# Two-layer hybrid attention and state-space decode step with paged caches

A Trainium2 kernel in Tile, and a series of changes to it. Each change is traced through the code, then its result is given.

The kernel runs two layers over 264 token columns, 256 of one prompt and 8 samples, with the features on the 128 partitions. The fp32 operands of most large matmuls are split into a rounded high part and a remainder, and `gemm8` adds three products per plane in PSUM. Generators such as `ada` and `compress` are drawn a step at a time between the steps of the main loops, so that their loads and matmuls fill gaps. Tiles come from tagged slots in a permanent pool, in phase pools opened by `begin` and closed by `end`, and in eight PSUM banks shared by the tags `at`, `mm`, `fl` and `o`. Semaphores and slot waits follow from the accesses to each tile, and `tc.keep_in_program_order` additionally fixes chosen instructions in code order.

## The inputs

The reference program's inputs, by name, type and shape:

~~~text
x_prompt: float32 [1, 256, 1024]
x_sample: float32 [8, 1, 1024]
cache_cmp_k: float32 [2, 80, 128, 2, 64]
cache_cmp_v: float32 [2, 80, 128, 2, 64]
cache_slc_k: float32 [2, 80, 128, 2, 64]
cache_slc_v: float32 [2, 80, 128, 2, 64]
state_win_k: float32 [2, 8, 512, 2, 64]
state_win_v: float32 [2, 8, 512, 2, 64]
state_ssm: float32 [2, 8, 8, 64, 64]
state_ssm_conv: float32 [2, 8, 3, 768]
state_ffn_conv: float32 [2, 8, 2, 2816]
page_table: int32 [8, 8]
c_prompt: float32 [1, 1024]
c_sample: float32 [8, 1024]
ada_w: float32 [2, 1024, 6144]
ada_b: float32 [2, 6144]
norm1_g: float32 [2, 1024]
norm2_g: float32 [2, 1024]
w_in: float32 [2, 1024, 2592]
cmpk_w1: float32 [2, 32, 64, 128]
cmpk_b1: float32 [2, 128]
cmpk_w2: float32 [2, 128, 64]
cmpv_w1: float32 [2, 32, 64, 128]
cmpv_b1: float32 [2, 128]
cmpv_w2: float32 [2, 128, 64]
ssm_conv_w: float32 [2, 4, 768]
ssm_conv_b: float32 [2, 768]
dt_bias: float32 [2, 8]
a_log: float32 [2, 8]
d_skip: float32 [2, 8]
ssm_norm_g: float32 [2, 512]
w_out: float32 [2, 1024, 1024]
ffn_w_up: float32 [2, 1024, 5632]
ffn_conv_w: float32 [2, 3, 2816]
ffn_conv_b: float32 [2, 2816]
ffn_w_down: float32 [2, 2816, 1024]
final_g: float32 [1024]
~~~

## The kernel

This version passes the check below. Parts that the changes do not touch are left out, as marked.

~~~python
from contextlib import ExitStack
import numpy as np
import concourse.bass as bass
import concourse.tile as tile
from concourse import mybir
from concourse._compat import with_exitstack
F32 = mybir.dt.float32
F32R = mybir.dt.float32r
I32 = mybir.dt.int32
AF = mybir.ActivationFunctionType
OP = mybir.AluOpType
AX = mybir.AxisListType
ET = mybir.EngineType
NL = 2
D = 1024
TP = 256
NS = 8
T = TP + NS
KC = 8
NFF = 22
PAST = 1024
NPG = 8
NPOOL = 80
NCMP = 63
EPS = 1e-6
TINY = 1.1754943508222875e-38
GELU_C = 0.7978845608028654
CONST_W = {}
from itertools import chain
ADA_BUFS = {"cmp": 3, "att": 2, "ffn": 4}
def _const_array():
    parts = []
    def add(name, a):
        a = np.asarray(a, np.float32)
        b = np.zeros((128, a.shape[1]), np.float32)
        b[:a.shape[0]] = a
        CONST_W[name] = (sum(x.shape[1] for x in parts), b.shape[1])
        parts.append(b)
    i = np.arange(128)
    slopes = 2.0 ** -(np.arange(8) + 1.0)
    r = i
    c4, rr = r // 32, r % 32
    live = rr < 16
    sp, h = rr // 8, rr % 8
    g = h // 4
    smp = 2 * c4 + sp
    slope = np.where(live, slopes[h], 0.0)
    add("ident", np.eye(128))
    add("one", np.ones((128, 1)))
    tri = (i[:, None] <= i[None, :])
    add("tri", tri)
    add("tneg", np.where(tri, 0.0, -1e30))
    same = (smp[:, None] == smp[None, :]) & (g[:, None] == g[None, :]) & live[:, None] & live[None, :]
    add("two", np.eye(2).reshape(1, 4).repeat(128, 0))
    add("same", same)
    q, k = i[:, None], i[None, :]
    diag = np.where(q >= k, q - k, 1e30)
    add("dist", np.concatenate([diag, 128.0 + q - k, diag], 1))
    n = np.arange(NCMP)
    add("cbias", -slope[:, None] * (PAST - (16 * n + 31))[None])
    n = np.arange(15)
    pb = np.zeros((128, 8, 2, 15))
    pm = np.zeros((128, 2, 15))
    for qt in range(2):
        dd = (qt * 128 + i)[:, None] - (16 * n + 31)[None]
        pm[:, qt] = dd >= 0
        for hh in range(8):
            pb[:, hh, qt] = np.where(dd >= 0, -slopes[hh] * dd, -1e30)
    add("pbias", pb.reshape(128, 240))
    add("pmask", pm.reshape(128, 30))
    add("slope", slope[:, None])
    hm = np.zeros((128, 3, 8))
    hm[i, :, h] = live[:, None]
    add("hmask", hm.reshape(128, 24))
    gcol = np.arange(128) // 64
    gm = (g[:, None] == gcol[None]) & live[:, None]
    add("gmask", gm)
    add("rmask", np.stack([live & (sp == s) for s in range(2)], 1))
    sel = np.zeros((8, 128))
    sel[smp[live], i[live]] = 1.0
    add("sels", sel)
    ov_n, ov_j = np.arange(NCMP), np.arange(16)
    add("overlap", (16 * ov_n[:, None] < 64 * ov_j[None] + 64) & (16 * ov_n[:, None] + 32 > 64 * ov_j[None]))
    add("sum4", np.tile(np.eye(32), (4, 1)))
    add("iota", np.broadcast_to(np.arange(16.0), (128, 16)))
    return np.concatenate(parts, 1)
CONSTS = _const_array()
@with_exitstack
def decode_step(ctx, tc, I, O):
    nc = tc.nc
    pinned = set()
    class Pinned:
        def __init__(self, name, engine):
            self.name, self.engine = name, engine
        def __getattr__(self, op):
            f = getattr(self.engine, op)
            def emit(*a, **k):
                ins = f(*a, **k)
                if self.name in pinned:
                    tc.keep_in_program_order(ins)
                return ins
            return emit
    V, S, G, PE = [Pinned(*z) for z in (("DVE", nc.vector), ("ACT", nc.scalar), ("POOL", nc.gpsimd), ("PE", nc.tensor))]
    P = ctx.enter_context(tc.tile_pool(name="sb", bufs=1))
    PS = ctx.enter_context(tc.tile_pool(name="ps", bufs=1, space=bass.MemoryType.PSUM))
# ... lines 106 to 108 left out
    def begin(name):
        c = tc.tile_pool(name=name, bufs=1, reuse_waits="tile")
        pools.append(c.__enter__())
        pools_names.append(name)
        return c
    def end(c):
        pools.pop()
        pools_names.pop()
        c.__exit__(None, None, None)
    def sb(shape, tag, bufs=1, dt=F32, pool=None):
        uid[0] += 1
        return (pool or P).tile([128] + list(shape), dt, tag=tag, bufs=bufs, name=f"{tag}_{uid[0]}")
    def ps(tag, bufs):
        uid[0] += 1
        return PS.tile([128, 512], F32, tag=tag, bufs=bufs, name=f"ps{tag}_{uid[0]}")
    def at():
        return ps("at", BANKS[0])
    def mm():
        return ps("mm", BANKS[1])
    def sx():
        return ps("at", BANKS[0])
    def fl():
        return ps("fl", 1)
    def s1(n=288):
        return sb([n], "s1", 6)
    def ph(shape, tag, bufs=1, dt=F32):
        return sb(shape, tag, bufs, dt, pools[-1])
    def small(shape, bufs=1, tag=None):
        return sb(shape, tag, bufs, F32, pools[-1])
# ... lines 138 to 140 left out
    K = {n: cst[:, o:o + w] for n, (o, w) in CONST_W.items()}
    ident, ones = K["ident"], K["one"].to_broadcast([128, 128])
    pt = P.tile([1, NS * NPG], I32, name="pt", tag="pt")
# ... lines 144 to 153 left out
    G.memset(qz, 0.0)
    def split(src, hi, lo):
        S.activation(hi, src, AF.Copy)
        V.tensor_tensor(lo, src, hi.bitcast(F32), op=OP.subtract)
    def wsplit(src):
# ... lines 159 to 161 left out
        return hi, lo
    def gemm8(out, w, a, a0=0, first=True, last=True, n=KC):
        whi, wlo = w
        ahi, alo = a
        for k in range(n):
            PE.matmul(out, whi[:, k, :], ahi[:, a0 + k, :], start=first and k == 0, stop=False)
            PE.matmul(out, whi[:, k, :], alo[:, a0 + k, :], start=False, stop=False)
            PE.matmul(out, wlo[:, k, :], ahi[:, a0 + k, :], start=False, stop=last and k == n - 1)
    def together(calls):
        for n, (out, w, a, start, stop) in enumerate(calls):
            if n == 0:
                PE.matmul(out, w, a, start=start, stop=stop)
                continue
            with tc.high_priority():
                tc.keep_in_program_order(PE.matmul(out, w, a, start=start, stop=stop))
# ... lines 177 to 184 left out
    G.memset(rows, 1.0)
    def inv_roots(acc, n, scale):
        V.tensor_copy(rows[:n, :T], acc)
        o = at()
        for c in range(3):
            PE.matmul(o[:, n * c:n * c + n], rows[:n, 128 * c:128 * c + 128], ident[:n, :n], start=True, stop=True)
        m, y, t, ti = [sb([6], f"rs{i}")[:, :3 * n] for i in range(4)]
        V.tensor_scalar(m, o[:, :3 * n], scale, EPS, op0=OP.mult, op1=OP.add)
        rsqrt(m, y, t, ti)
        out = []
        for i in range(n):
            o = mm()[:, :T]
            for c in range(3):
                w = min(128, T - 128 * c)
                PE.matmul(o[:, 128 * c:128 * c + w], y[:w, n * c + i:n * c + i + 1].to_broadcast([w, 128]), ident[:w, :w],
                          start=True, stop=True)
            out.append(o)
        return out
    SUMS = []
    def square(k):
        sq = s1()[:, :T]
        S.activation(sq, x[:, k, :], AF.Square)
        if k == 0:
            SUMS.append(rows[:, :T])
            G.tensor_copy(SUMS[-1], sq)
        elif k < KC - 1:
            G.tensor_tensor(SUMS[-1], SUMS[-1], sq, op=OP.add)
        else:
            acc = at()[:1, :T]
            PE.matmul(acc, K["one"], SUMS[-1], start=True, stop=False)
            PE.matmul(acc, K["one"], sq, start=False, stop=True)
            SUMS[-1] = acc
    def norm(a, sh, hi, lo):
        rs, = inv_roots(SUMS[-1], 1, 1.0 / D)
        ts = sb([KC, NS], "ts", 1)
        V.tensor_tensor(ts, x[:, :, TP:], a[:, :, 1:9], op=OP.mult)
        V.tensor_tensor(ts, ts, rs[:, TP:].unsqueeze(1).to_broadcast([128, KC, NS]), op=OP.mult)
        V.tensor_tensor(ts, ts, sh[:, :, 1:9], op=OP.add)
        S.activation(hi[:, :, TP:], ts, AF.Copy)
        V.tensor_tensor(lo[:, :, TP:], ts, hi[:, :, TP:].bitcast(F32), op=OP.subtract)
        for k in range(KC):
            t = s1()[:, :TP]
            V.scalar_tensor_tensor(t, x[:, k, :TP], a[:, k, 0:1], rs[:, :TP], op0=OP.mult, op1=OP.mult)
            S.activation(hi[:, k, :TP], t, AF.Identity, bias=sh[:, k, 0:1])
            V.scalar_tensor_tensor(lo[:, k, :TP], t, sh[:, k, 0:1], hi[:, k, :TP].bitcast(F32), op0=OP.add,
                                   op1=OP.subtract)
    def residual(m, out, gate):
        V.scalar_tensor_tensor(x[:, m, :TP], out[:, :TP], gate[:, m, 0:1], x[:, m, :TP], op0=OP.mult, op1=OP.add)
        t = sb([NS], "rt", 2)
        V.tensor_tensor(t, out[:, TP:T], gate[:, m, 1:9], op=OP.mult)
        V.tensor_tensor(x[:, m, TP:], x[:, m, TP:], t, op=OP.add)
    def wtile(src):
        t = sb([KC, 128], "st", WB[2])
        load(t, src)
        return t
    def load_pages(dst, src, s, a0, n, p0=0, pn=NPG):
        _, ids = nc.values_load_multi_w_load_instructions(
            pt[0:1, s * NPG + p0:s * NPG + p0 + pn], engines=[ET.SP], min_val=0, max_val=NPOOL - 1,
            skip_runtime_bounds_check_because="page ids of the pool")
        for i, v in enumerate(ids):
            load(dst[:, i], src[bass.ds(v, 1), :, a0:a0 + n, :].rearrange("o p a f -> (o p) a f"))
    MOD = {}
    def run(gen):
        for _ in gen:
            pass
    def ada(l, js, wide=0):
        if l not in MOD:
            MOD[l] = sb([48, 9], "mod", 2)
            b = sb([48], "adab", 2)
            load(b, I["adab"][l])
            MOD[l, "b"] = b
        for j in js:
            acc = fl()[:, :256]
            for kk in range(0, KC, 2):
                two = []
                if wide:
                    t = ph([2, 4, 256], "cpg", wide)
                    two = [(kk, t[:, 0]), (kk + 1, t[:, 1])]
                for k in (kk, kk + 1):
                    name = pools_names[-1]
                    if not wide:
                        t = sb([4, 256], "ada", ADA_BUFS[name[:3]], F32, pools[-2] if name == "attn1" else pools[-1])
                        two.append((k, t))
                    load(two[k - kk][1], I["ada"][l, j, k])
                together([(acc[32 * g:32 * g + 32, :], cs[:, k, :], t[:, g, :], k == 1, k == KC - 2)
                          for k, t in reversed(two) for g in range(4)])
                yield
            m = sb([256], "adam", 1)
            S.activation(m, acc, AF.Copy)
            tr = fl()
            for i in range(2):
                PE.transpose(tr[:, i * 128:(i + 1) * 128], m[:, i * 128:(i + 1) * 128], ident)
            V.tensor_tensor(MOD[l][:, 8 * j:8 * j + 8, :].rearrange("p (g i) m -> p g i m", g=4),
                            tr[:, :256].rearrange("p (i g m) -> p g i m", i=2, g=4)[:, :, :, 0:9],
                            MOD[l, "b"][:, 8 * j:8 * j + 8].rearrange("p (g i) -> p g i", g=4)
                            .unsqueeze(3).to_broadcast([128, 4, 2, 9]), op=OP.add)
    def gain(l, j, ng):
        a = sb([KC, 9], "gain", 2)
        V.scalar_tensor_tensor(a, MOD[l][:, 8 * j:8 * j + 8, :], 1.0, ng.unsqueeze(2).to_broadcast([128, KC, 9]),
                               op0=OP.add, op1=OP.mult)
        return a
    PAR = {}
    def params(l):
        w = I["par"].shape[2]
        t = sb([w], "par", 2)
        load(t, I["par"][l])
        o = 0
        p = {}
        for name, shape in PAR_SHAPES:
            n = int(np.prod(shape))
            v = t[:, o:o + n]
            o += n
            p[name] = v if len(shape) == 1 else v.rearrange(
                {2: "p (a b) -> p a b", 3: "p (a b c) -> p a b c"}[len(shape)],
                **dict(zip("ab", shape[:-1])))
        h = sb([6 * 5 + NFF * 4], "halfw", 2)
        V.tensor_scalar(h[:, :30], t[:, PAR_OFF["convw"]:PAR_OFF["convw"] + 30], 0.5, None, op0=OP.mult)
        V.tensor_scalar(h[:, 30:], t[:, PAR_OFF["ffnw"]:PAR_OFF["ffnw"] + NFF * 4], 0.5, None, op0=OP.mult)
        p["convh"] = h[:, :30].rearrange("p (a b) -> p a b", a=6)
        p["ffnh"] = h[:, 30:].rearrange("p (a b) -> p a b", a=NFF)
        w2 = sb([2, 64], "w2h", 2)
        V.tensor_scalar(w2, p["cw2"], 0.5, None, op0=OP.mult)
        p["w2h"] = w2
        PAR[l] = p
# ... lines 309 to 317 left out
    CMP = {}
    def compress(l, both, bufs):
# ... lines 320 to 323 left out
        W = {}
        def weights(kv):
# ... lines 326 to 330 left out
            W[kv] = (whi, wlo)
        def pages(s, kv, n):
            t = ph([NPG, 2 if both else 1, 128], "cpg", bufs)
            load_pages(t[:, :, :n], I["cmpc"][l], s, kv, n)
            return t
        def unit(kv, sp, raws):
            whi, wlo = W[kv]
            acc = ps("o", 1)
            o = acc[:, :252].rearrange("p (s n) -> p s n", s=2)
            first = True
            for jh in range(2):
                chi = sb([4, 2, 128], "whi", WB[0], F32R)
                clo = sb([4, 2, 128], "wlo", WB[1], F32R)
                for s in range(2):
                    src = raws[s].rearrange("p a (j m) -> p j a m", j=8)[:, jh * 4:jh * 4 + 4]
                    dhi, dlo = [z[:, :, s, :].rearrange("p j (q m) -> p j q m", q=NPG) for z in (chi, clo)]
                    S.activation(dhi, src, AF.Copy)
                    V.tensor_tensor(dlo, src, dhi.bitcast(F32), op=OP.subtract)
                for j in range(4):
                    for ab in range(2):
                        jj = ab * 8 + jh * 4 + j
                        a0 = 2 * ab
                        for w, d in ((whi, chi), (whi, clo), (wlo, chi)):
                            PE.matmul(o, w[:, jj, :], d[:, j, :, a0:a0 + 126], start=first,
                                      stop=(jh == 1 and j == 3 and ab == 1 and w is wlo))
                            first = False
            hid = ph([2, 126], "hid", 2)
            S.activation(hid, o, AF.Identity, bias=p["cb1"][:, kv:kv + 1])
            gelu2(hid.rearrange("p s n -> p (s n)"), 252)
            return kv, sp, hid
        def second(kv, sp, hid):
            hv = hid.rearrange("p s (n g) -> p g s n", g=2)
            o = sx()
            if kv == 0:
                for g in range(2):
                    PE.matmul(o[64 * g:64 * g + 64, :126].rearrange("p (s n) -> p s n", s=2), p["w2h"][:, 0, :],
                              hv[:, g], start=True, stop=True)
                S.activation(kc[:, 2 * sp:2 * sp + 2, :], o[:, :126].rearrange("p (s n) -> p s n", s=2), AF.Copy)
                return
            for s in range(2):
                for g in range(2):
                    PE.matmul(o[:NCMP, s * 128 + g * 64:s * 128 + g * 64 + 64], hv[:, g, s], p["w2h"][:, 1, :],
                              start=True, stop=True)
            S.activation(vc[:NCMP, 2 * sp:2 * sp + 2, :], o[:NCMP, :256].rearrange("p (s n) -> p s n", s=2), AF.Copy)
        late = None
        order = [(kv, sp) for sp in range(4) for kv in range(2)] if both else [(kv, sp) for kv in range(2) for sp in range(4)]
        for kv, sp in order:
            if kv not in W:
                weights(kv)
            if not both:
                raws = [pages(s, kv, 1)[:, :, 0, :] for s in (2 * sp, 2 * sp + 1)]
            elif kv == 0:
                pair = [pages(s, 0, 2) for s in (2 * sp, 2 * sp + 1)]
            if both:
                raws = [r[:, :, kv, :] for r in pair]
            new = unit(kv, sp, raws)
            if late:
                second(*late)
            late = new
            yield
        second(*late)
    def mtile(src, h, out=None):
        out = mm() if out is None else out
        gemm8(out[:, :T], wsplit(wtile(src)), h)
        return out
    def layer(l, A, pa, early, done, side, fill):
        p = PAR[l]
        def pha(shape, tag, bufs=1, dt=F32):
            return sb(shape, tag, bufs, dt, A)
        mod = MOD[l]
        hhi = sb([KC, T], "hhi", 1, F32R)
        hlo = sb([KC, T], "hlo", 1, F32R)
        norm(gain(l, 1, p["ng1"]), mod[:, 0:8, :], hhi, hlo)
        h = (hhi, hlo)
        for _ in range(GAP[l]):
            next(side, None)
        pb = begin(f"attn{l}") if early is None else None
        def slot(tag, shape, dt=F32):
            return sb(shape, tag, dict(whi=WB[0], wlo=WB[1], st=WB[2])[tag], dt)
        order = (0, 2, 4, 6, 1, 3, 5, 7)
        ring = []
        def fetch():
            n = len(ring)
            i, s = n // NS, order[n % NS]
            if i > 2:
                return
            t = ph([1024], "page", PAGES)
            if i == 2:
                load(t, I["wst"][l, s])
                store(O["wst"][l, s], t)
                v = t.rearrange("p (a c f) -> p a c f", a=2, c=4)
                ring.append((v[:, 0], v[:, 1]))
            else:
                v = t.rearrange("p (c a f) -> p c a f", a=2, c=4)
                load_pages(v, I["slcc"][l], s, 0, 2, 4 * i, 4)
                ring.append((v[:, :, 0, :], v[:, :, 1, :]))
        first = iter(()) if early is None else early()
        w = sb([KC, 32], "st", WB[2])
        load(w, I["wgd"][l])
        o = mm()
        for k4 in range(0, KC, 4):
            for n in range(2):
                for c in range(4):
                    PE.matmul(o[32 * c:32 * c + 32, :T], w[:, k4 + c, :], h[n][:, k4 + c, :].bitcast(F32),
                              start=k4 == 0 and n == 0, stop=k4 > 0 and n == 1)
        S.activation(rows[:, :T], o[:, :T], AF.Copy)
        gdp = at()
        gdv = gdp[:, :96].rearrange("p (t c) -> p t c", t=3)
        for t in range(3):
            PE.matmul(gdv[:, t, :], rows[:, t * 128:(t + 1) * 128], K["sum4"], start=True, stop=True)
        gates = pha([3, 24], "gates", 1)
        S.activation(gates, gdv[:, :, :24], AF.Exp, scale=-1.0)
# ... lines 443 to 461 left out
        dta = pha([3, 8], "dta", 1)
        V.scalar_tensor_tensor(dta, dt, -1.0, ea.unsqueeze(1).to_broadcast([128, 3, 8]), op0=OP.mult, op1=OP.mult)
        cst_in = pha([6, 32], "cstin", 1)
        load(cst_in, I["convst"][l])
        cout = pha([6, 35], "cout", 1)
        xc = pha([6, 288], "xc", 1)
        for m in range(6):
            if m % SX == 0:
                next(side, None)
            for _ in range(EARLY):
                next(first, None)
            o = mtile(I["win"][l, 10 + m], h)
            r = sb([291], "xr", 2)
            G.memset(r[:, 0:3], 0.0)
            G.tensor_copy(r[:, 259:291], cst_in[:, m, :])
            S.activation(r[:, 3:259], o[:, :TP], AF.Copy)
            S.activation(r[:, 262:291:4], o[:, TP:T], AF.Copy)
            G.tensor_copy(cout[:, m, :], r[:, 256:291])
            a = sb([288], "xa", 2)
            S.activation(a, r[:, 0:288], AF.Identity, scale=p["convh"][:, m, 0:1], bias=p["convh"][:, m, 4:5])
            for k in range(1, 4):
                V.scalar_tensor_tensor(a, r[:, k:k + 288], p["convh"][:, m, k:k + 1], a, op0=OP.mult, op1=OP.add)
            t = s1()
            S.activation(t, a, AF.Tanh)
            V.scalar_tensor_tensor(xc[:, m, :], t, 1.0, a, op0=OP.add, op1=OP.mult)
        store(O["conv"][l], cout)
        zz = pha([4, T], "zz", 1)
        def gating():
            for m in range(4):
# ... lines 491 to 493 left out
                yield
                gemm8(o[:, :T], [z[:, 4:] for z in spare], h, 4, first=False, n=4)
                t = s1()[:, :T]
                S.activation(t, o[:, :T], AF.Tanh, scale=0.5)
                V.scalar_tensor_tensor(zz[:, m, :], t, 1.0, o[:, :T], op0=OP.add, op1=OP.mult)
                yield
            outs.append(sb([KC, T], "hhi", 1, F32R))
            outs.append(sb([KC, T], "hlo", 1, F32R))
        q = pha([4, T], "q", 1)
        kv = pha([6, T], "kv", 1)
        for m in list(range(4, 10)) + list(range(4)):
            if m % SQ == 0:
                next(side, None)
            for _ in range(EARLY):
                next(first, None)
            if pb is not None and len(ring) < PAGES:
                fetch()
            o = mtile(I["win"][l, m], h)
            if m < 4:
                S.activation(q[:, m, :], o[:, :T], AF.Copy, scale=0.125)
            else:
                S.activation(kv[:, m - 4, :], o[:, :T], AF.Copy)
        store(O["kv"][l], kv)
        vt = pha([2, 2, 128], "vt", 1)
        vn = pha([2, 128], "vn", 1)
        for b, m in ((0, 3), (1, 5)):
            o = at()
            for t in range(2):
                PE.transpose(o[:, t * 128:(t + 1) * 128], kv[:, m, t * 128:(t + 1) * 128], ident)
            PE.transpose(o[:8, 256:384], kv[:, m, TP:], ident)
            S.activation(vt[:, b], o[:, :256].rearrange("p (t f) -> p t f", t=2), AF.Copy)
            S.activation(vn[:8, b], o[:8, 256:384], AF.Copy)
        run(first)
        run(side)
        if pb is None:
            done()
            pb = begin(f"attn{l}")
        def samples():
            for sp in range(2):
                for g in range(2):
                    V.tensor_copy(qz[64 * g:64 * g + 64, sp::2, 8 * sp + 4 * g:8 * sp + 4 * g + 4],
                                  q[64 * g:64 * g + 64, :, TP + sp::2].rearrange("p j c -> p c j"))
            kc, vc = CMP[l]
            rgp = sx()
# ... lines 538 to 544 left out
            for s in range(NS):
                c = s // 2
                PE.matmul(sp_[32 * c:32 * c + 32, :NCMP], qz[:, s, :], kc[:, s, :], start=s % 2 == 0, stop=s % 2 == 1)
            selfp = sx()
            for s in range(NS):
                c = s // 2
                PE.matmul(selfp[32 * c:32 * c + 32, :2], qz[:, s, :], kv[:, 2:5:2, TP + s], start=s % 2 == 0,
                          stop=s % 2 == 1)
            slf = small([2], 1, "slf")
            V.tensor_copy(slf, selfp[:, :2])
            while len(ring) < PAGES:
                fetch()
            pc = small([NCMP], 1, "pc")
            V.tensor_tensor(pc, sp_[:, :NCMP], K["cbias"], op=OP.add)
            st4 = small([8], 1, "st4")
            V.tensor_reduce(st4[:, 0:1], pc, axis=AX.X, op=OP.max)
            V.tensor_scalar(st4[:, 1:2], st4[:, 0:1], -1.0, None, op0=OP.mult)
            S.activation(pc, pc, AF.Exp, bias=st4[:, 1:2], accum_out=st4[:, 2:3])
            V.reciprocal(st4[:, 3:4], st4[:, 2:3])
            V.tensor_scalar(pc, pc, st4[:, 3:4], None, op0=OP.mult)
# ... lines 565 to 589 left out
            def base(i, sc):
# ... lines 591 to 594 left out
                    return
                v = sc.rearrange("p (b k) -> p b k", k=64)
                V.scalar_tensor_tensor(v, v, K["slope"], pen[:, 8 * i:8 * i + 8].unsqueeze(2).to_broadcast([128, 8, 64]),
                                       op0=OP.mult, op1=OP.add)
            def scores(i, sc):
                o = sx()
                for n, s in enumerate(order):
                    c = s // 2
                    PE.matmul(o[32 * c:32 * c + 32, :], qz[:, s, :], ring[NS * i + n][0], start=s % 2 == 0, stop=s % 2 == 1)
                V.tensor_tensor(sc, sc, o, op=OP.add)
            def transposed(sc, pT):
                o = mm()
                for j in range(4):
                    PE.transpose(o[:, j * 128:(j + 1) * 128], sc[:, j * 128:(j + 1) * 128], ident)
                S.activation(pT, o.rearrange("p (a b) -> p a b", a=4), AF.Copy)
            def values(i, pT, out, cmp=False):
                Ov = mm()[:, :256].rearrange("p (s f) -> p s f", s=2)
                for sp in range(2):
                    if cmp:
                        for c in range(4):
                            rows = slice(32 * c, 32 * c + 32)
                            PE.matmul(Ov[rows, sp, :], pcT[:NCMP, rows], vc[:NCMP, 2 * c + sp, :], start=sp == 0, stop=False,
                                      skip_group_check=True)
                    for ch in range(4):
                        for c in range(4):
                            rows = slice(32 * c, 32 * c + 32)
                            PE.matmul(Ov[rows, sp, :], pT[:, ch, rows], ring[NS * i + 4 * sp + c][1][:, ch, :],
                                      start=sp == 0 and ch == 0 and not cmp, stop=sp == 1 and ch == 3, skip_group_check=True)
                    for c in range(4):
                        fetch()
                if out is None:
                    out = small([128], 1, "ov" + "s-w"[i])
                    V.tensor_scalar(out, Ov[:, 0, :], K["rmask"][:, 0:1], None, op0=OP.mult)
                else:
                    V.scalar_tensor_tensor(out, Ov[:, 0, :], K["rmask"][:, 0:1], out, op0=OP.mult, op1=OP.add)
                V.scalar_tensor_tensor(out, Ov[:, 1, :], K["rmask"][:, 1:2], out, op0=OP.mult, op1=OP.add)
                return out
            scs = slot("whi", [2, 512])
# ... lines 633 to 635 left out
            for i in range(2):
                sc, pT = scs[:, i % 2], pTs[:, i % 2]
                base(i, sc)
                for _ in range(WAITS[i]):
# ... lines 640 to 673 left out
            V.tensor_scalar(wm[:, 1:2], wm[:, 0:1], slf[:, 1:2], -1.0, op0=OP.max, op1=OP.mult)
            S.activation(sc, sc, AF.Exp, bias=wm[:, 1:2], accum_out=wm[:, 2:3])
            S.activation(wm[:, 3:4], slf[:, 1:2], AF.Exp, bias=wm[:, 1:2])
            V.tensor_tensor(wm[:, 4:5], wm[:, 2:3], wm[:, 3:4], op=OP.add)
            V.reciprocal(wm[:, 5:6], wm[:, 4:5])
# ... lines 679 to 682 left out
            for _ in range(WAITS[3]):
                yield
            transposed(sc, pT)
            for _ in range(WAITS[4]):
                yield
            ov = values(2, pT, None, True)
            yield
            vrp = sx()
            PE.matmul(vrp[:, :256], K["sels"][:8, :], vn[:8].rearrange("p b f -> p (b f)"), start=True, stop=True)
            V.scalar_tensor_tensor(acc, vrp[:, :128], sm[:, 11:12], acc, op0=OP.mult, op1=OP.add)
            V.scalar_tensor_tensor(ov, acc, sm[:, 10:11], ov, op0=OP.mult, op1=OP.add)
            V.scalar_tensor_tensor(ov, vrp[:, 128:256], pself_w, ov, op0=OP.mult, op1=OP.add)
            V.tensor_tensor(ov, ov, K["gmask"], op=OP.mult)
            yield
            o = sx()
            PE.transpose(o[:, :128], ov, ident)
            os_ = small([128], 1, "os_")
            S.activation(os_, o[:, :128], AF.Copy)
            osv = os_.rearrange("p (c r) -> p c r", c=4)
            oat = small([4, NS], 1, "oat")
            for sp in range(2):
                V.tensor_tensor(oat[:, :, sp::2].rearrange("p j c -> p c j"), osv[:, :, 8 * sp:8 * sp + 4],
                                osv[:, :, 8 * sp + 4:8 * sp + 8], op=OP.add)
# ... lines 706 to 771 left out
        def prompt():
            def scores(j, b, km):
                sc = ph([2, 3, 128], "psc", PSC)
                sm = small([2, 8], 2, "psm")
                o = [at() for _ in range(2)]
                for a, n in ((0, 128), (128, 256)):
                    for g in range(2):
                        gs = slice(64 * g, 64 * g + 64)
                        PE.matmul(o[g][:, a:a + n], q[gs, j, a:a + 128], kv[gs, km, 0:n], start=True, stop=True)
                for g in range(2):
                    V.scalar_tensor_tensor(sc[:, g].rearrange("p a b -> p (a b)"), K["dist"], -2.0 ** -(4 * g + j + 1),
                                           o[g][:, :384], op0=OP.mult, op1=OP.add)
                m3 = small([2, 3], 2, "pm3")
                V.tensor_reduce(m3, sc, axis=AX.X, op=OP.max)
                V.tensor_tensor(m3[:, :, 1:2], m3[:, :, 1:2], m3[:, :, 2:3], op=OP.max)
                V.tensor_scalar(sm[:, :, 0:2], m3[:, :, 0:2], -1.0, None, op0=OP.mult)
                for g in range(2):
                    for t, (a0, a1) in enumerate(((0, 1), (1, 3))):
                        S.activation(sc[:, g, a0:a1, :], sc[:, g, a0:a1, :], AF.Exp, bias=sm[:, g, t:t + 1],
                                     accum_out=sm[:, g, 2 + t:3 + t])
                V.reciprocal(sm[:, :, 4:6], sm[:, :, 2:4])
                V.tensor_tensor(sm[:, :, 6:8], sm[:, :, 4:6],
                                gates[:, 0:2, 8 * (b + 1):8 * (b + 2)].rearrange("p t (g j) -> p j g t", g=2)[:, j],
                                op=OP.mult)
                for g in range(2):
                    for t, (a0, a1) in enumerate(((0, 1), (1, 3))):
                        G.tensor_scalar(sc[:, g, a0:a1, :], sc[:, g, a0:a1, :], sm[:, g, 6 + t:7 + t], 1.0, op0=OP.mult,
                                        op1=OP.mult)
                return sc
            def transposed(sc):
                out = []
                for g in range(2):
                    o = mm()
                    for a in range(3):
                        PE.transpose(o[:, a * 128:(a + 1) * 128], sc[:, g, a, :], ident)
                    out.append(ph([3, 128], "pT2", 2))
                    S.activation(out[g], o[:, :384].rearrange("p (a b) -> p a b", a=3), AF.Copy)
                return out
            def values(pT, acc, b):
                for a in range(2):
                    for g in range(2):
                        gs = slice(64 * g, 64 * g + 64)
                        PE.matmul(acc[gs, 128 * a:256], vt[:, b, a, gs], pT[g][:, 2 * a:2 + a, :], start=b == 0 and a == 0,
                                  stop=False)
            waiting, pT3 = [], None
            for i in range(8 + LAG):
# ... lines 818 to 823 left out
                if i < 8:
                    waiting.append(scores(i // 2, i % 2, (2, 4)[i % 2]))
                yield
                if i < LAG:
# ... lines 828 to 831 left out
                j, b = divmod(i - LAG, 2)
                pT = transposed(waiting.pop(0))
                yield
                if b == 0:
# ... lines 836 to 854 left out
        def mb():
            return ps("at", BANKS[0])
        def space_prompt():
# ... lines 858 to 888 left out
            LM = []
# ... lines 890 to 1043 left out
        for m in range(KC):
            w = slot("st", [4, 128])
            load(w, I["wout"][l, m, :, :4])
            hi, lo = [slot(n, [4, 128], F32R) for n in ("whi", "wlo")]
            split(w, hi, lo)
            o = mm()
            gemm8(o[:, :T], (hi, lo), outs, 0, n=4)
            if m:
                square(m - 1)
            residual(m, o, mod[:, 16:24, :])
        square(KC - 1)
        hhi = sb([KC, T], "hhi", 1, F32R)
        hlo = sb([KC, T], "hlo", 1, F32R)
        norm(gain(l, 4, p["ng2"]), mod[:, 24:32, :], hhi, hlo)
        h = (hhi, hlo)
        pf = begin(f"ffn{l}")
        fst = ph([NFF, 24], "fst", 1)
        load(fst, I["ffnst"][l])
        fout = ph([NFF, 26], "fout", 1)
        AH = [ph([KC, T], "act", 6, F32R) for _ in range(3)]
        AL = [ph([KC, T], "act", 6, F32R) for _ in range(3)]
        bg = [compress(l + 1, 0, 4), chain(ada(l, (5,)), ada(l + 1, (0, 1)))] if l + 1 < NL else [iter(()), ada(l, (5,))]
        for f in range(NFF):
            if f % 2 == 0:
                next(bg[0], None)
            if f % 2 == 0 or f < 4:
                next(bg[1], None)
            o = mtile(I["wup"][l, 2 * f], h)
            r = sb([282], "xr", 2)
            G.memset(r[:, 0:2], 0.0)
            G.tensor_copy(r[:, 258:282], fst[:, f, :])
            S.activation(r[:, 2:258], o[:, :TP], AF.Copy)
            S.activation(r[:, 260:282:3], o[:, TP:T], AF.Copy)
            G.tensor_copy(fout[:, f, :], r[:, 256:282])
            a = sb([280], "xa", 2)
            S.activation(a, r[:, 0:280], AF.Identity, scale=p["ffnh"][:, f, 0:1], bias=p["ffnh"][:, f, 3:4])
            for k in range(1, 3):
                V.scalar_tensor_tensor(a, r[:, k:k + 280], p["ffnh"][:, f, k:k + 1], a, op0=OP.mult, op1=OP.add)
            t = s1()[:, :280]
            S.activation(t, a, AF.Tanh)
            V.scalar_tensor_tensor(a, t, 1.0, a, op0=OP.add, op1=OP.mult)
            o = mtile(I["wup"][l, 2 * f + 1], h, at())
            u = s1()[:, :T]
            V.tensor_tensor(u[:, :TP], a[:, :TP], o[:, :TP], op=OP.mult)
            V.tensor_tensor(u[:, TP:], a[:, 258:280:3], o[:, TP:T], op=OP.mult)
            split(u, AH[f // 8][:, f % 8, :], AL[f // 8][:, f % 8, :])
        store(O["ffn"][l], fout)
        for b in bg:
            run(b)
        rest = ada(l + 1, (2, 3)) if l + 1 < NL else iter(())
        steps = DOWN
        o = None
        for b in range(NFF):
# ... lines 1097 to 1100 left out
                for i in range(8):
                    m, k = divmod(b * 8 + i, NFF)
                    if k == 0:
                        o = mm()
                    ah, al = AH[k // 8][:, k % 8, :], AL[k // 8][:, k % 8, :]
                    PE.matmul(o[:, :T], whi[:, i, :], ah, start=k == 0, stop=False)
                    PE.matmul(o[:, :T], whi[:, i, :], al, start=False, stop=False)
                    PE.matmul(o[:, :T], wlo[:, i, :], ah, start=False, stop=k == NFF - 1)
                    if k == NFF - 1:
                        residual(m, o, mod[:, 40:48, :])
                    if k == NFF // 2 and m:
                        square(m - 1)
        square(KC - 1)
        end(pf)
        return rest
    params(0)
    pa = begin("att0")
    A = pools[-1]
    p0 = begin("cmp0")
    units = compress(0, 1, 4)
    load(x, I["xT"])
    shift = ada(0, (0, 1), 4)
    for k in range(KC - 1):
        square(k)
    for _ in range(3):
        next(shift)
    load(cst, I["consts"])
    square(KC - 1)
    run(shift)
    for _ in range(FIRST):
        next(units)
    params(1)
    rest = layer(0, A, pa, lambda: units, lambda: end(p0), ada(0, (2, 3)), [ada(0, (4,))])
    pa = begin("att1")
    layer(1, pools[-1], pa, None, lambda: None, chain(rest, ada(1, (4,))), [])
    rs, = inv_roots(SUMS[-1], 1, 1.0 / D)
    fg = sb([KC], "fg", 1)
    load(fg, I["fg"])
    for k in range(KC):
        t = s1()[:, :T]
        V.scalar_tensor_tensor(t, x[:, k, :], fg[:, k:k + 1], rs, op0=OP.mult, op1=OP.mult)
        (nc.sync, nc.scalar)[k % 2].dma_start(O["y"][:, k, :], t)
PAR_SHAPES = [("ng1", (8,)), ("ng2", (8,)), ("convw", (6, 5)), ("ffnw", (NFF, 4)), ("dtb", (8,)), ("alog", (8,)),
              ("dsk", (4,)), ("sng", (4,)), ("cb1", (2,)), ("cw2", (2, 64))]
PAR_OFF = {}
_o = 0
for _n, _s in PAR_SHAPES:
    PAR_OFF[_n] = _o
    _o += int(np.prod(_s))
WB = (3, 3, 4)
PAGES, PSC = 8, 3
BANKS = (4, 2)
LAG = 2
WAITS = (0, 0, 0, 1, 1)
SEQ = ("ZBPPMASZPZMBMZZASPSZPPPPSPZAMMMBPSPPZMMAPMMBPPMMSAPBMSPMSASPMBZSMPSPMMSPSPMMPSPPPPPMPPPMPPPMSSSPMAMPAPPMMAPPMMSMP",) * 2
CYCLE = "PMZSPAMPSMPBMZ"
GAP = (0, 0)
DOWN = 4
PINS = ()
FIRST, EARLY = 1, 1
SX, SZ, SQ = 1, 1, 1
RATE = (1, 1, 2, 1)
OUTS = {"y": (128, KC, T), "kv": (NL, 128, 6, T), "wst": (NL, NS, 128, 1024),
        "ssmp": (NL, 128, 256), "ssms": (NL, 128, 4, NS, 64), "conv": (NL, 128, 6, 35), "ffn": (NL, 128, NFF, 26)}
def _layout(inp):
    f = {k: np.asarray(v) for k, v in inp.items()}
    A = {}
    ca = np.ascontiguousarray
    A["consts"] = CONSTS
    A["pt"] = f["page_table"].reshape(1, -1).astype(np.int32)
    tok = np.concatenate([f["x_prompt"][0], f["x_sample"][:, 0]], 0)
    A["xT"] = ca(tok.reshape(T, KC, 128).transpose(2, 1, 0))
    c = np.concatenate([f["c_prompt"], f["c_sample"], np.zeros((23, D), np.float32)], 0)
    A["cT"] = ca(c.reshape(32, KC, 128).transpose(2, 1, 0))
    A["ada"] = ca(f["ada_w"].reshape(NL, KC, 128, 6, 4, 256).transpose(0, 3, 1, 2, 4, 5))
    A["adab"] = ca(f["ada_b"].reshape(NL, 48, 128).transpose(0, 2, 1))
    def vec(a, n):
        return a.reshape(NL, n, 128).transpose(0, 2, 1)
# ... lines 1179 to 1198 left out
    def tiles(a):
        n, kk, m = a.shape
        return ca(a.reshape(n, kk // 128, 128, m // 128, 128).transpose(0, 3, 2, 1, 4))
# ... lines 1202 to 1211 left out
    def w1(a):
        return a.reshape(NL, 16, 2, 64, 128).transpose(0, 2, 3, 1, 4).reshape(NL, 128, 16, 128)
    A["cw1"] = ca(np.stack([w1(f["cmpk_w1"]), w1(f["cmpv_w1"])], 1))
    def cmp(a):
        b = a.reshape(NL, NPOOL, 8, 8, 2, 2, 64)
        return b.transpose(0, 1, 4, 6, 3, 2, 5).reshape(NL, NPOOL, 128, 128)
# ... lines 1218 to 1233 left out
def _outputs(r):
    ca = np.ascontiguousarray
    y = r["y"].transpose(2, 1, 0).reshape(T, D)
    out = [ca(y[:TP])[None], ca(y[TP:])[:, None]]
    kv = r["kv"].transpose(0, 2, 3, 1)
    for i in range(4):
        out.append(ca(kv[:, i, :TP]).reshape(NL, 1, TP, 2, 64))
        out.append(ca(kv[:, i, TP:]).reshape(NL, NS, 1, 2, 64))
    w = r["wst"].reshape(NL, NS, 128, 2, 4, 128)
    wk = w[:, :, :, 0].transpose(0, 1, 3, 4, 2).reshape(NL, NS, 512, 128)
    wv = w[:, :, :, 1].transpose(0, 1, 3, 2, 4).reshape(NL, NS, 512, 128)
    for old, i in ((wk, 4), (wv, 5)):
        out.append(ca(kv[:, i, :TP]).reshape(NL, 1, TP, 2, 64))
        out.append(np.concatenate([old[:, :, 1:], kv[:, i, TP:][:, :, None]], 2).reshape(NL, NS, 512, 2, 64))
    hf = r["ssmp"].reshape(NL, 2, 64, 4, 64).transpose(0, 1, 3, 4, 2)
    out.append(ca(hf).reshape(NL, 1, 8, 64, 64))
    out.append(ca(r["ssms"].reshape(NL, 128, 4, NS, 64).transpose(0, 3, 2, 1, 4)).reshape(NL, NS, 8, 64, 64))
    cv = r["conv"].reshape(NL, 128, 6, 35).transpose(0, 3, 2, 1).reshape(NL, 35, 768)
    out.append(ca(cv[:, None, :3]))
    out.append(ca(cv[:, 3:].reshape(NL, NS, 4, 768)[:, :, 1:]))
    fo = r["ffn"].reshape(NL, 128, NFF, 26).transpose(0, 3, 2, 1).reshape(NL, 26, 2816)
    out.append(ca(fo[:, None, :2]))
    out.append(ca(fo[:, 2:].reshape(NL, NS, 3, 2816)[:, :, 1:]))
    return tuple(out)
def kernel(**inputs):
    import concourse.bacc as _bacc
    from concourse.bass_utils import run_bass_kernel_spmd as _run
    arrays = _layout(inputs)
    nc = _bacc.Bacc("TRN2", target_bir_lowering=False, num_devices=1)
    I, O, feed = {}, {}, {}
    for n, a in arrays.items():
        feed[f"in_{n}_dram"] = np.ascontiguousarray(a)
        I[n] = nc.dram_tensor(f"in_{n}_dram", a.shape, mybir.dt.from_np(a.dtype), kind="ExternalInput").ap()
    for n, shape in OUTS.items():
        O[n] = nc.dram_tensor(f"out_{n}_dram", shape, F32, kind="ExternalOutput").ap()
    with tile.TileContext(nc) as tc:
        decode_step(tc, I, O)
    r = _run(nc, [feed], core_ids=[0])
    return _outputs({n: r.results[0][f"out_{n}_dram"] for n in OUTS})
~~~

## The check

Each version is built for the chip and then run in the instruction-level simulator with its race detector on. The run must end, and the outputs must be finite and agree with the reference within bounds. A version can fail by a data race (a PSUM bank conflict among them), a semaphore race, a deadlock, NaN or inf, wrong values, a read of memory that it has not written, or a refusal by the build. The simulator fills memory that was never written with NaN and refuses most reads of bytes that still belong to an earlier tile. Tile gives a tile its slot at its first write; tiles of one tag take their slots in the order in which the code first writes them, while other ready work may be reordered; a deadlock over slots is found when the kernel is built.

## Change 1, to the kernel above

~~~diff
--- before.py
+++ after.py
@@ -205,17 +205,41 @@
         sq = s1()[:, :T]
         S.activation(sq, x[:, k, :], AF.Square)
         if k == 0:
-            SUMS.append(rows[:, :T])
-            G.tensor_copy(SUMS[-1], sq)
-        elif k < KC - 1:
-            G.tensor_tensor(SUMS[-1], SUMS[-1], sq, op=OP.add)
-        else:
-            acc = at()[:1, :T]
-            PE.matmul(acc, K["one"], SUMS[-1], start=True, stop=False)
-            PE.matmul(acc, K["one"], sq, start=False, stop=True)
-            SUMS[-1] = acc
+            G.tensor_copy(rows[:, :T], sq)
+        elif k < KC - 2:
+            G.tensor_tensor(rows[:, :T], rows[:, :T], sq, op=OP.add)
+        if k < KC - 2:
+            return
+        if k == KC - 2:
+            SUMS.append(at())
+            for c in range(3):
+                PE.matmul(SUMS[-1][:, c:c + 1], rows[:, 128 * c:128 * c + 128], K["one"], start=c == 0, stop=False,
+                          skip_group_check=True)
+        for c in range(3):
+            w = min(128, T - 128 * c)
+            PE.matmul(SUMS[-1][:w, c:c + 1], sq[:, 128 * c:128 * c + w], K["one"], start=False, stop=k == KC - 1,
+                      skip_group_check=True)
+    def root():
+        m, y, t, u = [sb([6], f"rs{i}")[:, :3] for i in range(4)]
+        V.tensor_scalar(m, SUMS[-1][:, :3], 1.0 / D, EPS, op0=OP.mult, op1=OP.add)
+        V.tensor_scalar(y.bitcast(I32), m.bitcast(I32), -0.5, float(0x5F3759DF), op0=OP.mult, op1=OP.add)
+        V.tensor_tensor(t, y, y, op=OP.mult)
+        V.scalar_tensor_tensor(t, t, -0.5, m, op0=OP.mult, op1=OP.mult)
+        V.scalar_tensor_tensor(y, t, 1.5, y, op0=OP.add, op1=OP.mult)
+        V.tensor_tensor(t, y, y, op=OP.mult)
+        V.tensor_tensor(t, t, m, op=OP.mult)
+        V.scalar_tensor_tensor(u, t, -10.0 / 3.0, t, op0=OP.add, op1=OP.mult)
+        V.scalar_tensor_tensor(y, u, 5.0, y, op0=OP.add, op1=OP.mult)
+        d = s1()
+        V.scalar_tensor_tensor(d[:, :256].rearrange("p (c t) -> p c t", c=2),
+                               y[:, 0:2].unsqueeze(2).to_broadcast([128, 2, 128]), 0.375,
+                               ident.unsqueeze(1).to_broadcast([128, 2, 128]), op0=OP.mult, op1=OP.mult)
+        V.tensor_scalar(d[:, 256:T], ident[:, :NS], y[:, 2:3], 0.375, op0=OP.mult, op1=OP.mult)
+        o = mm()[:, :T]
+        PE.matmul(o, ones, d[:, :T], start=True, stop=True)
+        return o
     def norm(a, sh, hi, lo):
-        rs, = inv_roots(SUMS[-1], 1, 1.0 / D)
+        rs = root()
         ts = sb([KC, NS], "ts", 1)
         V.tensor_tensor(ts, x[:, :, TP:], a[:, :, 1:9], op=OP.mult)
         V.tensor_tensor(ts, ts, rs[:, TP:].unsqueeze(1).to_broadcast([128, KC, NS]), op=OP.mult)
@@ -1120,11 +1144,12 @@
     units = compress(0, 1, 4)
     load(x, I["xT"])
     shift = ada(0, (0, 1), 4)
-    for k in range(KC - 1):
+    for k in range(KC - 2):
         square(k)
     for _ in range(3):
         next(shift)
     load(cst, I["consts"])
+    square(KC - 2)
     square(KC - 1)
     run(shift)
     for _ in range(FIRST):
@@ -1133,7 +1158,7 @@
     rest = layer(0, A, pa, lambda: units, lambda: end(p0), ada(0, (2, 3)), [ada(0, (4,))])
     pa = begin("att1")
     layer(1, pools[-1], pa, None, lambda: None, chain(rest, ada(1, (4,))), [])
-    rs, = inv_roots(SUMS[-1], 1, 1.0 / D)
+    rs = root()
     fg = sb([KC], "fg", 1)
     load(fg, I["fg"])
     for k in range(KC):
~~~

The squared sums are now accumulated as three token columns of an `at()` PSUM tile, and a new `root()` takes the inverse root and broadcasts it through a diagonal and a `ones` matmul. Two things are to be checked: whether the single `start` at `c == 0` leaves all three columns of `SUMS[-1]` holding each square exactly once, and whether `root()` yields the inverse root for every token with finite padding rows.

At `k == KC - 2` three matmuls on `rows` write columns 0, 1 and 2 of one `at()` tile, a full 2 KiB bank, and only `c == 0` has `start`. By the Trainium skill's PSUM page that flag clears the written bits of the whole bank in the quadrants written, here all four; later matmuls overwrite where a bit is clear and add where it is set. Same-bank accesses keep code order, so columns 1 and 2 are overwritten, then planes 6 and 7 add through `sq`. `rows` holds planes 0 to 5, so each plane counts once.

`G.memset(rows, 1.0)` leaves columns 264 to 383 at 1.0, so partitions 8 to 127 of column 2 hold 128 and get a finite root. The seed is within 3.5 %, the Newton step leaves about 2e-3, and the third-order step cubes that. Each column of `d` has one nonzero entry, which `ones` spreads to 128 partitions. Both opening `square` calls that read `K["one"]` follow `load(cst, I["consts"])`.

Verdict: it passes the check.

Result: the version passed the check.

## Change 2, on top of change 1

~~~diff
--- before.py
+++ after.py
@@ -230,7 +230,7 @@
         V.tensor_tensor(t, t, m, op=OP.mult)
         V.scalar_tensor_tensor(u, t, -10.0 / 3.0, t, op0=OP.add, op1=OP.mult)
         V.scalar_tensor_tensor(y, u, 5.0, y, op0=OP.add, op1=OP.mult)
-        d = s1()
+        d = rows
         V.scalar_tensor_tensor(d[:, :256].rearrange("p (c t) -> p c t", c=2),
                                y[:, 0:2].unsqueeze(2).to_broadcast([128, 2, 128]), 0.375,
                                ident.unsqueeze(1).to_broadcast([128, 2, 128]), op0=OP.mult, op1=OP.mult)
@@ -250,8 +250,12 @@
             t = s1()[:, :TP]
             V.scalar_tensor_tensor(t, x[:, k, :TP], a[:, k, 0:1], rs[:, :TP], op0=OP.mult, op1=OP.mult)
             S.activation(hi[:, k, :TP], t, AF.Identity, bias=sh[:, k, 0:1])
-            V.scalar_tensor_tensor(lo[:, k, :TP], t, sh[:, k, 0:1], hi[:, k, :TP].bitcast(F32), op0=OP.add,
-                                   op1=OP.subtract)
+            if k % 2:
+                S.activation(t, t, AF.Identity, bias=sh[:, k, 0:1])
+                G.tensor_tensor(lo[:, k, :TP], t, hi[:, k, :TP].bitcast(F32), op=OP.subtract)
+            else:
+                V.scalar_tensor_tensor(lo[:, k, :TP], t, sh[:, k, 0:1], hi[:, k, :TP].bitcast(F32), op0=OP.add,
+                                       op1=OP.subtract)
     def residual(m, out, gate):
         V.scalar_tensor_tensor(x[:, m, :TP], out[:, :TP], gate[:, m, 0:1], x[:, m, :TP], op0=OP.mult, op1=OP.add)
         t = sb([NS], "rt", 2)
@@ -426,8 +430,6 @@
         hlo = sb([KC, T], "hlo", 1, F32R)
         norm(gain(l, 1, p["ng1"]), mod[:, 0:8, :], hhi, hlo)
         h = (hhi, hlo)
-        for _ in range(GAP[l]):
-            next(side, None)
         pb = begin(f"attn{l}") if early is None else None
         def slot(tag, shape, dt=F32):
             return sb(shape, tag, dict(whi=WB[0], wlo=WB[1], st=WB[2])[tag], dt)
@@ -1078,18 +1080,22 @@
         square(KC - 1)
         hhi = sb([KC, T], "hhi", 1, F32R)
         hlo = sb([KC, T], "hlo", 1, F32R)
+        pf = begin(f"ffn{l}")
+        bg = [compress(l + 1, 0, 4), chain(ada(l, (5,)), ada(l + 1, (0, 1)))] if l + 1 < NL else [iter(()), ada(l, (5,))]
+        for _ in range(GAP[0]):
+            next(bg[1], None)
         norm(gain(l, 4, p["ng2"]), mod[:, 24:32, :], hhi, hlo)
         h = (hhi, hlo)
-        pf = begin(f"ffn{l}")
         fst = ph([NFF, 24], "fst", 1)
         load(fst, I["ffnst"][l])
         fout = ph([NFF, 26], "fout", 1)
         AH = [ph([KC, T], "act", 6, F32R) for _ in range(3)]
         AL = [ph([KC, T], "act", 6, F32R) for _ in range(3)]
-        bg = [compress(l + 1, 0, 4), chain(ada(l, (5,)), ada(l + 1, (0, 1)))] if l + 1 < NL else [iter(()), ada(l, (5,))]
         for f in range(NFF):
-            if f % 2 == 0:
+            if f % 2 == 0 and f:
+                pinned.update(("DVE", "ACT") if f == 2 else ())
                 next(bg[0], None)
+                pinned.clear()
             if f % 2 == 0 or f < 4:
                 next(bg[1], None)
             o = mtile(I["wup"][l, 2 * f], h)
@@ -1135,6 +1141,8 @@
                     if k == NFF // 2 and m:
                         square(m - 1)
         square(KC - 1)
+        for _ in range(GAP[1]):
+            next(rest, None)
         end(pf)
         return rest
     params(0)
@@ -1179,7 +1187,7 @@
 WAITS = (0, 0, 0, 1, 1)
 SEQ = ("ZBPPMASZPZMBMZZASPSZPPPPSPZAMMMBPSPPZMMAPMMBPPMMSAPBMSPMSASPMBZSMPSPMMSPSPMMPSPPPPPMPPPMPPPMSSSPMAMPAPPMMAPPMMSMP",) * 2
 CYCLE = "PMZSPAMPSMPBMZ"
-GAP = (0, 0)
+GAP = (2, 2)
 DOWN = 4
 PINS = ()
 FIRST, EARLY = 1, 1
~~~

The change builds the diagonal in `rows`, moves odd `lo` subtractions to `G`, opens `ffn` before the second `norm`, pins one `compress` step, and redraws `GAP` steps of `ada`. Two things are to be checked: whether the instructions pinned at `f == 2` can issue in program order without a slot cycle, and whether `rows` is free when `root()` writes it and read before its next write.

At `f == 2` of layer 0 one step of `compress(l + 1, 0, 4)` has its DVE and ACT instructions kept in code order; layer 1 draws from `iter(())`. The step writes two `chi` and two `clo` tiles from tags of three slots, one `hid` of two and two `cpg` of four. A `chi` slot comes free with the last read of an earlier `whi` tile, and in this loop each such tile is last read in code before the third one after it is written. Every slot, operand and order wait of a pinned instruction points to earlier code, so no circle closes.

`root()` reads `SUMS[-1]` first, and that needs the matmuls on `rows` to be done, so the plane sums are spent when the diagonal is written. All 264 columns are rewritten; columns 264 to 383 keep 1.0. The `ones` matmul reads the diagonal before the next writers in code, the copy for `gates` and the copy in `square(0)`, and a write waits for earlier reads of its tile.

Verdict: it passes the check.

Result: the version passed the check.

## Change 3, to the kernel above

~~~diff
--- before.py
+++ after.py
@@ -247,7 +247,7 @@
     def run(gen):
         for _ in gen:
             pass
-    def ada(l, js, wide=0):
+    def ada(l, js):
         if l not in MOD:
             MOD[l] = sb([48, 9], "mod", 2)
             b = sb([48], "adab", 2)
@@ -257,15 +257,11 @@
             acc = fl()[:, :256]
             for kk in range(0, KC, 2):
                 two = []
-                if wide:
-                    t = ph([2, 4, 256], "cpg", wide)
-                    two = [(kk, t[:, 0]), (kk + 1, t[:, 1])]
                 for k in (kk, kk + 1):
                     name = pools_names[-1]
-                    if not wide:
-                        t = sb([4, 256], "ada", ADA_BUFS[name[:3]], F32, pools[-2] if name == "attn1" else pools[-1])
-                        two.append((k, t))
-                    load(two[k - kk][1], I["ada"][l, j, k])
+                    t = sb([4, 256], "ada", ADA_BUFS[name[:3]], F32, pools[-2] if name == "attn1" else pools[-1])
+                    load(t, I["ada"][l, j, k])
+                    two.append((k, t))
                 together([(acc[32 * g:32 * g + 32, :], cs[:, k, :], t[:, g, :], k == 1, k == KC - 2)
                           for k, t in reversed(two) for g in range(4)])
                 yield
@@ -380,7 +376,10 @@
             if not both:
                 raws = [pages(s, kv, 1)[:, :, 0, :] for s in (2 * sp, 2 * sp + 1)]
             elif kv == 0:
-                pair = [pages(s, 0, 2) for s in (2 * sp, 2 * sp + 1)]
+                pair = [pages(s, 0, 2 if sp else 1) for s in (2 * sp, 2 * sp + 1)]
+            elif sp == 0:
+                for s in range(2):
+                    load_pages(pair[s][:, :, 1:], I["cmpc"][l], s, 1, 1)
             if both:
                 raws = [r[:, :, kv, :] for r in pair]
             new = unit(kv, sp, raws)
@@ -417,7 +416,6 @@
             t = ph([1024], "page", PAGES)
             if i == 2:
                 load(t, I["wst"][l, s])
-                store(O["wst"][l, s], t)
                 v = t.rearrange("p (a c f) -> p a c f", a=2, c=4)
                 ring.append((v[:, 0], v[:, 1]))
             else:
@@ -1063,6 +1061,7 @@
         AH = [ph([KC, T], "act", 6, F32R) for _ in range(3)]
         AL = [ph([KC, T], "act", 6, F32R) for _ in range(3)]
         bg = [compress(l + 1, 0, 4), chain(ada(l, (5,)), ada(l + 1, (0, 1)))] if l + 1 < NL else [iter(()), ada(l, (5,))]
+        old = [(a, s) for a in range(NL) for s in range(NS)] if l + 1 == NL else []
         for f in range(NFF):
             if f % 2 == 0:
                 next(bg[0], None)
@@ -1075,6 +1074,9 @@
             S.activation(r[:, 2:258], o[:, :TP], AF.Copy)
             S.activation(r[:, 260:282:3], o[:, TP:T], AF.Copy)
             G.tensor_copy(fout[:, f, :], r[:, 256:282])
+            if old and f >= 2:
+                a, i = old.pop()
+                tc.keep_in_program_order(store(O["wst"][a, i], I["wst"][a, i]))
             a = sb([280], "xa", 2)
             S.activation(a, r[:, 0:280], AF.Identity, scale=p["ffnh"][:, f, 0:1], bias=p["ffnh"][:, f, 3:4])
             for k in range(1, 3):
@@ -1117,18 +1119,18 @@
     pa = begin("att0")
     A = pools[-1]
     p0 = begin("cmp0")
-    units = compress(0, 1, 4)
-    load(x, I["xT"])
-    shift = ada(0, (0, 1), 4)
-    for k in range(KC - 1):
-        square(k)
-    for _ in range(3):
-        next(shift)
-    load(cst, I["consts"])
-    square(KC - 1)
-    run(shift)
-    for _ in range(FIRST):
+    units, third = compress(0, 1, 4), ada(0, (0, 1))
+    for i in range(len(START)):
         next(units)
+        if i == 0:
+            load(cst, I["consts"])
+            load(x, I["xT"])
+        for _ in range(START[i]):
+            next(third, None)
+        if i == 1:
+            for k in range(KC):
+                square(k)
+    run(third)
     params(1)
     rest = layer(0, A, pa, lambda: units, lambda: end(p0), ada(0, (2, 3)), [ada(0, (4,))])
     pa = begin("att1")
@@ -1157,7 +1159,7 @@
 GAP = (0, 0)
 DOWN = 4
 PINS = ()
-FIRST, EARLY = 1, 1
+START, EARLY = (3, 3, 2, 0), 1
 SX, SZ, SQ = 1, 1, 1
 RATE = (1, 1, 2, 1)
 OUTS = {"y": (128, KC, T), "kv": (NL, 128, 6, T), "wst": (NL, NS, 128, 1024),
~~~

The change drops the wide `ada` path, starts `compress` first by `START`, splits the first page loads, and copies `wst` DRAM to DRAM in the last layer. Two things are to be checked: whether the `START` order lets every `ada`, `cpg` and `at` tile get its slot with `cst` and `x` loaded before their readers, and whether the `old` copies write all of `O["wst"]`.

In `cmp0` the tag `cpg` has four slots and `ada` three. `pages(s, 0, 1)` writes plane 0 of the first two page tiles, and the load under `elif sp == 0` writes plane 1 before unit (1, 0) reads it. From the fourth on, each `ada` tile takes a slot last read by matmuls of an earlier step. `cst` and `x` load in trip 0, after a `next(units)` whose printed lines read neither. The fifth draw of `third`, in trip 1, is the first to use `ident`, and the squares follow it, so both loads precede these readers. By `norm` the tag `at` has seen four tiles, three from `second` and the `acc` of `square(7)`; the fifth, in `inv_roots`, takes the first one's slot, already copied out. All waits point to earlier code.

`old` holds 2 × 8 = 16 pairs in layer 1. Trips f = 2 to 21 offer 20 pops, so the last pair goes at f = 17. Each copies one `[128, 1024]` block from an input, and together they cover `O["wst"]`.

Verdict: it passes the check.

Result: the version passed the check.

## Change 4, to the kernel above

~~~diff
--- before.py
+++ after.py
@@ -257,15 +257,11 @@
             acc = fl()[:, :256]
             for kk in range(0, KC, 2):
                 two = []
-                if wide:
-                    t = ph([2, 4, 256], "cpg", wide)
-                    two = [(kk, t[:, 0]), (kk + 1, t[:, 1])]
                 for k in (kk, kk + 1):
                     name = pools_names[-1]
-                    if not wide:
-                        t = sb([4, 256], "ada", ADA_BUFS[name[:3]], F32, pools[-2] if name == "attn1" else pools[-1])
-                        two.append((k, t))
-                    load(two[k - kk][1], I["ada"][l, j, k])
+                    t = sb([4, 256], "ada", ADA_BUFS[name[:3]], F32, pools[-2] if name == "attn1" else pools[-1])
+                    load(t, I["ada"][l, j, k])
+                    two.append((k, t))
                 together([(acc[32 * g:32 * g + 32, :], cs[:, k, :], t[:, g, :], k == 1, k == KC - 2)
                           for k, t in reversed(two) for g in range(4)])
                 yield
~~~

The change removes the branch that placed `ada` weights in wide `cpg` tiles, so every call loads single `ada` tiles while `wide` stays in the signature. Two things are to be checked: whether three `ada` slots in `cmp0` serve the pairs that `together` consumes in program order without a cycle, and whether the `ada` and `cpg` tiles fit and get slots in `cmp0` together.

Each step now loads two `[4, 256]` tiles into a tag of `ADA_BUFS["cmp"]` = 3 slots. Tiles 2s and 2s + 1 of step s wait for tiles 2s − 4 and 2s − 1. Those are last read by the eight matmuls of steps s − 2 and s − 1, which stand earlier in the code and need their own loads, `cs` and the `fl` bank. Seven matmuls of a step are kept in program order, so they also wait for earlier PE code. No matmul waits for a tile of a later step, and the 8 steps with 16 tiles pass through three slots without a circle.

`ada(0, (2, 3))`, drawn as `side` with `wide` 0 while `cmp0` is the top pool, already claims three `ada` slots of 4 KiB per partition there. The `cpg` tag keeps four slots sized by the `[NPG, 2, 128]` tile, 8 KiB, the same as the `[2, 4, 256]` tile that left it. Neither tag grows, and `cpg` now serves only `pages`, so both fit as they did.

Verdict: it passes the check.

Result: the version passed the check.

## Change 5, on top of change 2

~~~diff
--- before.py
+++ after.py
@@ -1141,8 +1141,6 @@
                     if k == NFF // 2 and m:
                         square(m - 1)
         square(KC - 1)
-        for _ in range(GAP[1]):
-            next(rest, None)
         end(pf)
         return rest
     params(0)
~~~

The change removes the loop that drew `GAP[1]` steps of `rest` before `end(pf)`, leaving those `ada` steps to the next layer's `side`. Two things are to be checked: whether the later steps get their `ada` and `fl` slots once they are drawn under `attn1`, and whether `run(side)` completes `MOD[1]` parts 2 and 3 before `residual` and `gain` read them.

Layer 1 has `early` None, so `attn1` is opened over `att1` and `ada` takes `pools[-2]` with `ADA_BUFS["att"]` = 2 slots. The two tiles of a step wait for the two of the step before, whose eight matmuls are earlier in the code. `fl` has one bank: `acc` is held for four steps and copied to `m`, then `tr` takes the bank and is read into `MOD[l]`, then the next `acc` comes. `run(b)` had already exhausted `ada(l + 1, (0, 1))`, so the bank has no open user when `rest` begins. Each wait points to earlier code, so every step gets its slots.

`side` is `chain(rest, ada(1, (4,)))`; the loop with `DOWN` = 4 has already drawn 4 of the 8 yields of `rest`, so 4 + 4 = 8 yields remain, and the ninth draw completes it. The convolution loop draws 6 times and the next loop 10 times, and `run(side)` follows. Parts 2, 3 and 4 are therefore written before `residual` reads `mod[:, 16:24, :]` and before the second `norm` reads parts 3 and 4. The first `norm` needs only parts 0 and 1.

Verdict: it passes the check.

Result: the version passed the check.

## Change 6, to the kernel above

~~~diff
--- before.py
+++ after.py
@@ -1125,6 +1125,7 @@
     for _ in range(3):
         next(shift)
     load(cst, I["consts"])
+    square(KC - 2)
     square(KC - 1)
     run(shift)
     for _ in range(FIRST):
~~~

The change adds a call of `square(KC - 2)` between the load of `cst` and `square(KC - 1)` at the start of the kernel. Two things are to be checked: whether `SUMS[-1]` counts the square of each `x[:, k, :]` exactly once when the `acc` matmuls read it, and whether the `s1` tile of each call is read before its slot is given out again.

The loop `for k in range(KC - 1):` already calls `square` for k = 0 to 6. At k = 0 `rows[:, :T]` becomes `SUMS[-1]` and receives plane 0; each k from 1 to 6 runs `G.tensor_tensor(SUMS[-1], SUMS[-1], sq, op=OP.add)`. The new call has k = 6 again, still below `KC - 1`, so it adds plane 6 a second time to the same `rows`. `square(KC - 1)` then sums `rows` and plane 7 over the partitions. Each token's `acc` holds nine plane terms for eight, with plane 6 counted twice.

Each call writes its own `s1` tile, read by one copy or add on `G`, or by the last matmul for k = 7. A slot is given out again only after its tile is read, and with six slots a tile's reader stands before the sixth tile after it, so no slot wait closes a circle and this place holds.

The first `norm` of layer 0 divides the inflated sum by `D` as if it were right. For planes of equal energy the root falls by 1 − √(8/9), about 6 %, and `hhi` and `hlo` carry that into everything projected from them. The outputs are wrong.

Verdict: it gives wrong values.

Result: the version gave wrong values.

~~~text
output 0 (1, 256, 1024): relative error 1.215e-01 (under 2e-2 is asked for); farthest at (0, 37, 532): -2.9878833293914795 for 4.17827033996582
output 1 (8, 1, 1024): relative error 7.231e-02 (under 2e-2 is asked for); farthest at (3, 0, 617): -14.603154182434082 for -9.998830795288086
output 2 (2, 1, 256, 2, 64): relative error 7.522e-02 (under 2e-2 is asked for); farthest at (1, 0, 212, 0, 8): -0.8801615238189697 for 1.1878857612609863
output 3 (2, 8, 1, 2, 64): relative error 5.349e-02 (under 2e-2 is asked for); farthest at (1, 3, 0, 0, 8): -3.312762975692749 for -4.092485427856445
output 4 (2, 1, 256, 2, 64): relative error 7.586e-02 (under 2e-2 is asked for); farthest at (1, 0, 166, 1, 54): -4.277395248413086 for -2.3279898166656494
[cut]
~~~

## Change 7, on top of change 1

~~~diff
--- before.py
+++ after.py
@@ -1144,7 +1144,7 @@
     units = compress(0, 1, 4)
     load(x, I["xT"])
     shift = ada(0, (0, 1), 4)
-    for k in range(KC - 2):
+    for k in range(KC - 1):
         square(k)
     for _ in range(3):
         next(shift)
~~~

The change extends the opening loop to `range(KC - 1)`, so `square(KC - 2)` is called in the loop and again after the load of `cst`. Two things are to be checked: whether every `square` call that reads `K["one"]` comes after `load(cst, I["consts"])`, and whether the `SUMS[-1]` that `root()` reads holds each plane's square exactly once.

The opening loop now runs k = 0 to 6. For k up to 5 `square` leaves at `if k < KC - 2:`. At k = 6 it takes an `at()` tile and issues three matmuls on `rows` and three on `sq`, all with `K["one"]` as the moving operand. `K["one"]` is a slice of `cst`, and `load(cst, I["consts"])`, the only printed write of `cst`, stands after the loop and after three `next(shift)`. The matmuls have no write to wait for, while the load must wait for their reads. They read bytes of `cst` that nothing has written.

`square(KC - 2)` does not change `rows`, which still holds planes 0 to 5. The second call appends a new tile, starts it afresh at `c == 0`, and planes 6 and 7 add once each. `root()` reads this tile as `SUMS[-1]`, so its count is right and the first tile is abandoned. A chip would only place leftover products in a bank that nobody reads; the simulator's rule on unwritten memory is broken, and the run ends at that read.

Verdict: it reads memory that it has not written, or goes out of bounds.

Result: the version read memory that it had not written, or went out of bounds.

~~~text
RuntimeError: Attempt to read data for sbuf tensor cst_1_61 (id: 6) accessed memory that's uninitialized
~~~

## Change 8, on top of change 2

~~~diff
--- before.py
+++ after.py
@@ -1152,7 +1152,7 @@
     units = compress(0, 1, 4)
     load(x, I["xT"])
     shift = ada(0, (0, 1), 4)
-    for k in range(KC - 2):
+    for k in range(KC - 1):
         square(k)
     for _ in range(3):
         next(shift)
~~~

The change extends the opening loop to `range(KC - 1)`, so `square(KC - 2)` is issued before the three `shift` steps as well as after the load of `cst`. Two things are to be checked: whether `K["one"]` is written before each matmul that `square` issues on it, and whether the second `SUMS.append(at())` leaves `root()` a tile with each square counted once.

In the version it starts from, `square` reads `K["one"]` from k = 6 on: three matmuls on `rows` and three on `sq` for k = 6, three on `sq` for k = 7. The loop now reaches k = 6. Code order is then squares 0 to 6, three steps of `shift`, `load(cst, I["consts"])`, and squares 6 and 7. `K["one"]` lies in `cst`, so the first six matmuls read `cst` ahead of its load, and a load later in the code is held behind those reads. The first of them, at `c == 0`, meets memory that was never written.

Each call at k = 6 runs `SUMS.append(at())`, so two of the four `at` slots are used. Between the calls nothing writes `rows`: `root()`, which builds its diagonal there, first comes in `layer`. The second tile thus gets planes 0 to 5 from `rows` and planes 6 and 7 once each, and `root()` reads that one. On a chip the first tile's contents would be harmless; the read of unwritten `cst` breaks the simulator's rule and stops the run.

Verdict: it reads memory that it has not written, or goes out of bounds.

Result: the version read memory that it had not written, or went out of bounds.

~~~text
RuntimeError: Attempt to read data for sbuf tensor cst_1_61 (id: 6) accessed memory that's uninitialized
~~~
